# Reordered start-up and interleaved query projection: earlier first weight chunks, activation-table touch, deferred residual scaling

A Trainium2 kernel in raw Bass, reviewed for correctness before it was run.

## The reference

~~~python
import math
import jax, jax.numpy as jnp
from jax import lax
import numpy as np
D_MODEL = 2048
BATCH = 1
SEQ = 256
DEPTH = 2
DEC_BATCH = 8
DEC_SEQ = 8
PAST_LEN = 2048
PAGE_SIZE = 128
N_MIXERS = 2
N_RET_LAYERS = (DEPTH + 1) // 2
N_CONV_LAYERS = DEPTH // 2
N_META = 16
RET_HEADS = 8
RET_DK = D_MODEL // RET_HEADS
RET_DV = 2 * RET_DK
RET_QK = RET_HEADS * RET_DK
RET_V = RET_HEADS * RET_DV
CHUNK = 128
CONV_WIDTH = 3
CONV_E = D_MODEL
ROPE_BASE = 10000.0
LN_EPS = 1e-5
GN_EPS = 1e-6
DEEPNORM_ALPHA = (2.0 * DEPTH) ** 0.25
DEEPNORM_BETA = (8.0 * DEPTH) ** -0.25
kernel_name = "retnet_shortconv_hybrid_step"
def _decay_log():
    return jnp.log1p(-jnp.exp2(-5.0 - jnp.arange(RET_HEADS, dtype=jnp.float32)))
def layer_norm(x, g, b):
    xf = x.astype(jnp.float32)
    mu = jnp.mean(xf, axis=-1, keepdims=True)
    var = jnp.mean(jnp.square(xf - mu), axis=-1, keepdims=True)
    y = (xf - mu) * lax.rsqrt(var + LN_EPS)
    return (y * g.astype(jnp.float32) + b.astype(jnp.float32)).astype(x.dtype)
def rotary(t, pos):
    half = t.shape[-1] // 2
    freqs = ROPE_BASE ** (-jnp.arange(half, dtype=jnp.float32) * 2.0 / t.shape[-1])
    ang = pos.astype(jnp.float32)[:, None] * freqs[None, :]
    cos = jnp.cos(ang).astype(t.dtype)
    sin = jnp.sin(ang).astype(t.dtype)
    t1, t2 = t[..., :half], t[..., half:]
    return jnp.concatenate([t1 * cos - t2 * sin, t1 * sin + t2 * cos], axis=-1)
def retention_chunk(q, k, v, S):
    dt = q.dtype
    L = q.shape[2]
    lg = _decay_log()
    idx = jnp.arange(L, dtype=jnp.float32)
    diff = idx[:, None] - idx[None, :]
    dmask = jnp.exp(jnp.where(diff[None] >= 0, diff[None] * lg[:, None, None], -jnp.inf)).astype(dt)
    q_decay = jnp.exp((idx + 1.0)[None, :] * lg[:, None]).astype(dt)
    k_decay = jnp.exp((L - 1.0 - idx)[None, :] * lg[:, None]).astype(dt)
    s_decay = jnp.exp(L * lg).astype(dt)
    scores = jnp.einsum('bhld,bhmd->bhlm', q, k) * dmask
    out = (jnp.einsum('bhlm,bhmv->bhlv', scores, v)
           + jnp.einsum('bhld,bhdv->bhlv', q, S) * q_decay[:, :, None])
    S_new = S * s_decay[:, None, None] + jnp.einsum('bhmd,bhmv->bhdv', k * k_decay[:, :, None], v)
    return out, S_new
def retention_prompt(q, k, v):
    B = q.shape[0]
    S0 = jnp.zeros((B, RET_HEADS, RET_DK, RET_DV), q.dtype)
    out_meta, S = retention_chunk(q[:, :, :N_META], k[:, :, :N_META], v[:, :, :N_META], S0)
    def to_chunks(t):
        t = t[:, :, N_META:]
        b, h, l, d = t.shape
        return t.reshape(b, h, l // CHUNK, CHUNK, d).transpose(2, 0, 1, 3, 4)
    def step(S, qkv):
        qc, kc, vc = qkv
        o, S = retention_chunk(qc, kc, vc, S)
        return S, o
    S, outs = lax.scan(step, S, (to_chunks(q), to_chunks(k), to_chunks(v)))
    outs = outs.transpose(1, 2, 0, 3, 4).reshape(B, RET_HEADS, -1, RET_DV)
    return jnp.concatenate([out_meta, outs], axis=2), S
def retention_layer(h, pos, w_in, w_out, state):
    B, L, _ = h.shape
    proj = h @ w_in
    q, k, v, g = jnp.split(proj, [RET_QK, 2 * RET_QK, 2 * RET_QK + RET_V], axis=-1)
    q = q.reshape(B, L, RET_HEADS, RET_DK).transpose(0, 2, 1, 3)
    k = k.reshape(B, L, RET_HEADS, RET_DK).transpose(0, 2, 1, 3)
    v = v.reshape(B, L, RET_HEADS, RET_DV).transpose(0, 2, 1, 3)
    q = rotary(q, pos) * jnp.asarray(RET_DK ** -0.5, q.dtype)
    k = rotary(k, pos)
    if state is None:
        y, S_new = retention_prompt(q, k, v)
    else:
        y, S_new = retention_chunk(q, k, v, state.astype(q.dtype))
    yf = y.astype(jnp.float32)
    mu = jnp.mean(yf, axis=-1, keepdims=True)
    var = jnp.mean(jnp.square(yf - mu), axis=-1, keepdims=True)
    yn = ((yf - mu) * lax.rsqrt(var + GN_EPS)).astype(h.dtype)
    yn = yn.transpose(0, 2, 1, 3).reshape(B, L, RET_V)
    return (jax.nn.silu(g) * yn) @ w_out, S_new
def conv_layer(h, w_in, conv_w, w_out, state):
    L = h.shape[1]
    proj = h @ w_in
    b_gate, c_gate, v, z = jnp.split(proj, 4, axis=-1)
    u = c_gate * v
    if state is None:
        up = jnp.pad(u, ((0, 0), (CONV_WIDTH - 1, 0), (0, 0)))
    else:
        up = jnp.concatenate([state.astype(u.dtype), u], axis=1)
    conv = sum(conv_w[j] * up[:, j:j + L] for j in range(CONV_WIDTH))
    new_state = up[:, -(CONV_WIDTH - 1):]
    return (jax.nn.silu(z) * b_gate * conv) @ w_out, new_state
def setup_inputs(seed: int = 0) -> dict:
    key = jax.random.key(seed)
    ks = jax.random.split(key, 13)
    f32 = jnp.float32
    x_prompt = jax.random.normal(ks[0], (BATCH, SEQ, D_MODEL), f32)
    x_sample = jax.random.normal(ks[1], (DEC_BATCH, DEC_SEQ, D_MODEL), f32)
    gam = 1.0 - np.exp2(-5.0 - np.arange(RET_HEADS, dtype=np.float32))
    s_scale = jnp.asarray((1.0 / (1.0 - gam)) ** 0.5, f32)[None, None, :, None, None]
    state_ret = jax.random.normal(ks[2], (N_RET_LAYERS, DEC_BATCH, RET_HEADS, RET_DK, RET_DV), f32) * s_scale
    state_conv = jax.random.normal(ks[3], (N_CONV_LAYERS, DEC_BATCH, CONV_WIDTH - 1, CONV_E), f32)
    meta = jax.random.normal(ks[4], (N_META, D_MODEL), f32)
    w_ret_in = jax.random.normal(ks[5], (N_RET_LAYERS, D_MODEL, 2 * RET_QK + 2 * RET_V), f32) * D_MODEL ** -0.5
    w_ret_out = (jax.random.normal(ks[6], (N_RET_LAYERS, RET_V, D_MODEL), f32)
                 * (2.0 / (RET_V + D_MODEL)) ** 0.5 * DEEPNORM_BETA)
    w_conv_in = jax.random.normal(ks[7], (N_CONV_LAYERS, D_MODEL, 4 * CONV_E), f32) * D_MODEL ** -0.5
    conv_w = jax.random.normal(ks[8], (N_CONV_LAYERS, CONV_WIDTH, CONV_E), f32) * CONV_WIDTH ** -0.5
    w_conv_out = (jax.random.normal(ks[9], (N_CONV_LAYERS, CONV_E, D_MODEL), f32)
                  * (2.0 / (CONV_E + D_MODEL)) ** 0.5 * DEEPNORM_BETA)
    ln_g = 1.0 + 0.02 * jax.random.normal(ks[10], (DEPTH, D_MODEL), f32)
    ln_b = 0.02 * jax.random.normal(ks[11], (DEPTH, D_MODEL), f32)
    return {"x_prompt": x_prompt, "x_sample": x_sample, "state_ret": state_ret, "state_conv": state_conv,
            "meta": meta, "w_ret_in": w_ret_in, "w_ret_out": w_ret_out, "w_conv_in": w_conv_in,
            "conv_w": conv_w, "w_conv_out": w_conv_out, "ln_g": ln_g, "ln_b": ln_b}
def reference(x_prompt, x_sample, state_ret, state_conv, meta, w_ret_in, w_ret_out,
              w_conv_in, conv_w, w_conv_out, ln_g, ln_b):
    B = x_prompt.shape[0]
    xp = jnp.concatenate(
        [jnp.broadcast_to(meta[None].astype(x_prompt.dtype), (B, N_META, D_MODEL)), x_prompt], axis=1)
    xs = x_sample
    pos_p = jnp.arange(N_META + x_prompt.shape[1], dtype=jnp.int32)
    pos_s = PAST_LEN + jnp.arange(x_sample.shape[1], dtype=jnp.int32)
    alpha = jnp.asarray(DEEPNORM_ALPHA, xp.dtype)
    ret_p, ret_s, conv_p, conv_s = [], [], [], []
    for i in range(DEPTH):
        j = i // N_MIXERS
        if i % N_MIXERS == 0:
            mp, sp = retention_layer(xp, pos_p, w_ret_in[j], w_ret_out[j], None)
            ms, ss = retention_layer(xs, pos_s, w_ret_in[j], w_ret_out[j], state_ret[j])
            ret_p.append(sp)
            ret_s.append(ss)
        else:
            mp, sp = conv_layer(xp, w_conv_in[j], conv_w[j], w_conv_out[j], None)
            ms, ss = conv_layer(xs, w_conv_in[j], conv_w[j], w_conv_out[j], state_conv[j])
            conv_p.append(sp)
            conv_s.append(ss)
        xp = layer_norm(alpha * xp + mp, ln_g[i], ln_b[i])
        xs = layer_norm(alpha * xs + ms, ln_g[i], ln_b[i])
    y_prompt = xp[:, N_META:]
    y_sample = xs
    return (y_prompt, y_sample, jnp.stack(ret_p), jnp.stack(ret_s), jnp.stack(conv_p), jnp.stack(conv_s))
_drawn_inputs = setup_inputs
def setup_inputs(seed=0):
    import zlib
    import numpy as np
    out = dict(_drawn_inputs(seed))
    spreads = {}
    factors = {}
    for name, (base, spread) in spreads.items():
        noise = np.random.default_rng([zlib.crc32(name.encode()), seed]).standard_normal(out[name].shape)
        drawn = base * np.exp(spread * noise) if base else spread * noise
        out[name] = __import__('jax').numpy.asarray(drawn.astype(out[name].dtype))
    for name, factor in factors.items():
        out[name] = (out[name] * factor).astype(out[name].dtype)
    return out
~~~

## The kernel before

This version passed the check below.

Parts that the change does not touch are left out, as marked.

~~~python
import math
from contextlib import ExitStack
import numpy as np
import concourse.bass as bass
from concourse import mybir
F32 = mybir.dt.float32
F32R = mybir.dt.float32r
ALU = mybir.AluOpType
ACT = mybir.ActivationFunctionType
P = 128
D = 2048
KT = D // P
SEQ, META, NB, DSEQ, PAST = 256, 16, 8, 8, 2048
NSAMP = NB * DSEQ
PROMPT = META + SEQ
T = PROMPT + NSAMP
WIDTH = 3
CUT = META - (WIDTH - 1)
N = T - CUT
NOUT = N - (WIDTH - 1)
NP_ = PROMPT - CUT
HEADS, DK, DV = 8, 256, 512
DKB, DVB = DK // P, DV // P
ALPHA = float(np.float32(4.0 ** 0.25))
LN_EPS, GN_EPS = 1e-5, 1e-6
KEY = [(0, 128), (128, 128), (256, 80)]
QRY = [(0, 128 - CUT), (128 - CUT, 128), (256 - CUT, 80)]
SC = [(0, NP_), (128 - CUT, NP_ - (128 - CUT)), (256 - CUT, 80)]
A_AT = [0, NP_ + NSAMP, NP_ + NSAMP + SC[1][1] + NSAMP]
A_LEN = A_AT[2] + 80
M_AT = [0, SC[0][1], SC[0][1] + SC[1][1]]
QD_AT = M_AT[2] + SC[2][1]
KD_AT = QD_AT + NSAMP
TAB = KD_AT + T
HALF = 1024
WARM = 22
CPH = 32
RAW = 4
SPL = 2
NE = KT
CPE = 8
HEAD_CH = HEADS * CPH
CONV_CH = NE * CPE
OUT_CH = KT * 2
ROWS_U = 10
FIRST, SUMS, SQS, TURN, LESS = 4, KT - 2, (6, KT - 2), 3, (KT, 13)
QS_AT = {5: (0,), 6: (1,), 7: (2,), 10: (3, 4), 11: (5,), 12: (6, 7), 13: (8,), 14: (9, 10), 15: (11,),
         16: (12, 13), 17: (14,), 18: (15,)}
KV_AT = {25: 0, 29: 1, 33: 2, 37: 3}
KU_AT = {26 + t: t for t in range(16)}
EARLY = (4, 9)
XC = 8
KV_NEXT = 2
KV_END, KU_END = {25: 0, 29: 1}, {26: (0,), 27: (1,), 28: (2, 3)}
KV_CONV = {(0, 4): 2, (1, 1): 3}
KU_CONV = {(0, 0): 4, (0, 1): 5, (0, 2): 6, (0, 3): 7, (0, 5): 8, (0, 6): 9, (0, 7): 10, (1, 0): 11,
           (1, 2): 12, (1, 3): 13, (1, 4): 14, (1, 5): 15}
KS_AT = {17: (0, 1, 2), 18: (3, 4, 5), 19: (6, 7), 20: (8, 9), 21: (10, 11)}
VS_AT = {22: (8, 9, 10, 11), 23: (0, 1, 2), 24: (3, 4, 5), 25: (6, 7)}
C_HI = (1, 1, 0, 0), (1, 0, 1, 0)
SA_AT = {5: 0, 7: 1, 12: 2, 14: 3, 16: 4, 17: 5, 18: 6, 20: 7}
def due(table, i, first=False, last=None):
    own = [(0, t) for t in ([table[i]] if i in table else [])] if last is None else [(0, t) for t in last.get(i, ())]
    return own + ([(1, table[i + CPH])] if i + CPH in table and not first else [])
# ... lines 65 to 69 left out
def hybrid_step(nc, x_t, w_head, w_conv, w_cout, s_in, tables, trig, consts, lnp, cw, cs_in,
                y_t, s_prompt, s_out, cs_out):
    ctx = ExitStack()
    with ctx:
        def sb(name, shape, dt=F32):
            return ctx.enter_context(nc.sbuf_tensor(name, [P] + shape, dt))
        def count(name, per=1, credit=0):
            return Count(ctx.enter_context(nc.semaphore(name)), per, credit)
# ... lines 78 to 84 left out
        bank_p = [ctx.enter_context(nc.psum_tensor(f"proj{i}", [P, 512], F32)) for i in range(2)]
        bank_q = ctx.enter_context(nc.psum_tensor("qs", [P, 512], F32))
        bank_r = [ctx.enter_context(nc.psum_tensor(f"side{i}", [P, 512], F32)) for i in range(5)]
# ... lines 88 to 94 left out
        def rb(name, shape, dt=F32):
            return ret.enter_context(nc.sbuf_tensor(name, [P] + shape, dt))
# ... lines 97 to 131 left out
        m_hi, m_lo = sb("m_hi", [NE, NOUT], F32R), sb("m_lo", [NE, NOUT], F32R)
        cwt, csi = sb("conv_w", [NE, WIDTH]), sb("conv_state_in", [NE, NB, 2])
        cso = sb("conv_state_out", [NE, 1 + NB, 2])
        w_j = sb("conv_w_block", [WIDTH])
        c_sb, z_sb, b_z, cv, m_f = (sb(n, [w]) for n, w in (
            ("c_gate", N), ("silu_z", NOUT), ("gate_product", NOUT), ("conv", NOUT), ("m", NOUT)))
        u = sb("u", [NP_ + NB * ROWS_U])
        u_s = u[:, NP_:].rearrange("p (b r) -> p b r", r=ROWS_U)
        cv_s = cv[:, SEQ:].rearrange("p (b r) -> p b r", r=DSEQ)
        con_in, trig_in, ln_in, cw_in = count("con_in"), count("trig_in"), count("ln_in"), count("cw_in")
        x_in = [count(f"x_in{i}") for i in range(XC)]
        x_h, x_l, x_acc = count("x_hi_made"), count("x_lo_made"), count("residual_made")
        warm_set = count("warm_zeros_set")
        half_set, fold_set, touch_set, zero_set = count("minus_half_set"), count("fold_set"), count("touch_set"), count("zeros_set")
        w_in = [count(f"w_in{s}", 16 * CPH // RAW) for s in range(RAW)]
        w_h = count("w_hi_made", CPH)
        w_l = count("w_lo_made", CPH, RAW)
        w_hu, w_lu = count("w_hi_used", CPH, SPL), count("w_lo_used", CPH, SPL)
        o_even = count("out_even_done", 8)
        p_act = count("proj_read_act", 8)
        p_dve = count("proj_read_dve", 20, 2)
        tab_in = count("tab_in")
        q_t, q_rot, q_h, q_l = count("q_temp"), count("q_rotated", 2), count("q_hi_made"), count("q_lo_made")
        qs_t, qz_h, qz_l = count("q_decayed"), count("q_spread_hi"), count("q_spread_lo")
        k_t, k_rot, k_h, k_l = count("k_temp"), count("k_rotated", 2), count("k_hi_made"), count("k_lo_made")
# ... lines 157 to 202 left out
        def conv_done(j, i):
            return j * CPE + (HEAD_CH + SPL + i + 1)
        def out_done(j, i):
            return j * 4 + (HEAD_CH + CONV_CH + SPL + i + 1)
        block = ctx.enter_context(nc.Block())
        def w(src, slot):
            return src[:, slot, :].rearrange("p (k n) -> p k n", k=8)
        @block.sync
        def _(sp):
            def load_chunk(base, r, per, i, src):
                sp.wait_ge(w_l.sem, r * per + (base + i + 1))
                sp.dma_start(w_raw[:, i % RAW, :], src).then_inc(w_in[i % RAW].sem, 16)
            for c in range(XC):
                cs = slice(c * KT // XC, (c + 1) * KT // XC)
                sp.dma_start(acc[:, cs, :], x_t[:, cs, :]).then_inc(x_in[c].sem, 16)
                if c in (1, 3):
                    load_chunk(0, 0, CPH, c // 2, w_head[0, c // 2])
            sp.dma_start(tr[:, :, :], trig).then_inc(trig_in.sem, 16)
            sp.dma_start(con[:, :], consts).then_inc(con_in.sem, 16)
            sp.dma_start(sdec[:, :], tables[0, :, TAB:TAB + HEADS]).then_inc(trig_in.sem, 16)
            sp.dma_start(lnt[:, :, :, :], lnp).then_inc(ln_in.sem, 16)
            def stack_rows(n, hi, lo, of, st, ps, st_in, ps_in):
                c, f = (n // 2, n % 2) if n < 8 else (n - 8, 0)
                rows = hi if C_HI[of][c] else lo
                if n < 8:
                    t0 = META + f * (NSAMP // 2)
                    sp.dma_start(st[c:P:4, f, :].bitcast(F32), rows[t0:t0 + NSAMP // 2, 2, :].bitcast(F32)).then_inc(st_in.sem, 16)
                else:
                    sp.dma_start(ps[META * c:META * c + META, :].bitcast(F32), rows[0:META, 2, :].bitcast(F32)).then_inc(ps_in.sem, 16)
            def head_loads(h, first):
                for i in range(first, CPH):
                    load_chunk(0, h, CPH, i, w_head[h, i])
# ... lines 235 to 237 left out
                        sp.wait_ge(vn_l.sem, vn_l.at(h, 3))
                    for n in KS_AT.get(i, ()):
                        stack_rows(n, k_hi, k_lo, 0, k_st, k_ps, ks_in, kp_in)
                    for n in VS_AT.get(i, ()):
                        stack_rows(n, v_hi, v_lo, 1, v_st, v_ps, vs_in, vp_in)
                    if i in SA_AT:
                        b = SA_AT[i]
                        sp.wait_ge(s_l.sem, s_l.at(h, 2 * b - 2))
                        if b == 0:
                            sp.sem_inc(passed.sem, 1)
                            sp.wait_ge(st_free.sem, st_free.at(h, 0))
                        sp.dma_start(sa[:, b % 2, :, :], s_in[b, h]).then_inc(sa_in[b % 2].sem, 16)
            head_loads(0, 2)
            with sp.Fori(1, HEADS) as h:
                head_loads(h, 0)
            with sp.Fori(0, NE) as j:
                for i in range(CPE):
                    load_chunk(HEAD_CH, j, CPE, i, w_conv[j, i])
            with sp.Fori(0, OUT_CH // 4) as j:
                for i in range(4):
                    load_chunk(HEAD_CH + CONV_CH, j, 4, i, w_cout[j, i])
            groups = [(0, 4), (4, 8), (8, 12), (12, 14), (14, 16)]
            for a, b in groups:
                sp.wait_ge(n_o[1].sem, b)
                sp.dma_start(y_t[:, a:b, :], acc[:, a:b, META:T]).then_inc(y_out.sem, 16)
            sp.wait_ge(y_out.sem, 16 * len(groups))
            sp.wait_ge(cs_st.sem, 16)
        @block.gpsimd
        def _(pool):
# ... lines 267 to 273 left out
            pool.memset(mv[:, :, :], 0.0).then_inc(zero_set.sem, 1)
            pool.wait_ge(x_in[XC - 1].sem, 16)
            pool.dma_start(tab[:, :], tables[0, :, 0:TAB]).then_inc(tab_in.sem, 16)
            for b in range(4):
# ... lines 278 to 311 left out
            def rest_of_states(h, end):
# ... lines 313 to 325 left out
                if not end:
                    reload(h, NB - 1, 1)
            def head(h, first, last):
                if not first:
                    rest_of_states(h, False)
# ... lines 331 to 379 left out
            pool.wait_ge(cs_st.sem, 16)
        @block.scalar
        def _(act):
            def round_chunk(base, r, per, i):
                rounds = per // RAW
                first = base // RAW
                act.wait_ge(w_in[i % RAW].sem, r * (16 * rounds) + 16 * (first + i // RAW + 1))
                act.wait_ge(w_hu.sem, r * per + (base + i + 1))
                act.wait_ge(w_l.sem, r * per + (base + i + 1 - SPL + RAW))
                act.copy(w_hi[:, i % SPL, :], w_raw[:, i % RAW, :]).then_inc(w_h.sem, 1)
            act.sem_inc(st_read.sem, st_read.credit)
            act.wait_ge(touch_set.sem, 1)
            for c in range(XC):
                cs = slice(c * KT // XC, (c + 1) * KT // XC)
                act.wait_ge(x_in[c].sem, 16)
                act.copy(xh[:, cs, :], acc[:, cs, :]).then_inc(x_h.sem, 1)
                if c in (1, 5):
                    round_chunk(0, 0, CPH, c // 4)
            act.wait_ge(zero_set.sem, 1)
            def first_mean(n):
                act.wait_ge(n_first[n].sem, 1)
                act.activation(cols(ln_c, n), bank_q[:, 2 * n:N], ACT.Copy, scale=float(KT // FIRST)).then_inc(n_c[n].sem, 1)
            def square(n, slot, made):
                act.wait_ge(n_x[n].sem, made)
                x = cols(ln_x[:, slot], n)
                act.activation(x, x, ACT.Square).then_inc(n_sq[n].sem, 1)
            def head(h, first, last=False):
                act.activation(gate_touch[:, :], gate_touch[:, :], ACT.Silu).then_inc(gate_set.sem, 1)
                def s_round(t):
                    b = t // 2
                    if t % 2 == 0:
                        act.wait_ge(sa_in[b % 2].sem, h * 64 + 16 * (b // 2 + 1))
                    act.wait_ge(s_q.sem, s_q.at(h, t - 1))
                    act.copy(s_hi[:, t % 2, :], sa[:, b % 2, t % 2, :]).then_inc(s_h.sem, 1)
                def z_round(*js):
                    for j in js:
                        act.wait_ge(z_f.sem, z_f.at(h, j + 1))
                        act.copy(z_hi[:, j, :], tmp[:, j % 2, 0:N]).then_inc(z_h.sem, 1)
                def side(i):
                    if first and i == 2:
                        act.wait_ge(con_in.sem, 16)
                        act.copy(fold[:, :], fold_raw).then_inc(fold_set.sem, 1)
                    if i == 4:
                        act.wait_ge(q_rot.sem, q_rot.at(h, 2))
                        act.copy(q_hi, q_raw).then_inc(q_h.sem, 1)
                        act.wait_ge(qs_t.sem, qs_t.at(h))
                        act.copy(qz_rows[:, :, :, 0:8],
                                 tmp[:, 0, 0:DKB * NSAMP].rearrange("p (d b r) -> p d b r", d=DKB, b=NB)
                                 ).then_inc(qz_h.sem, 1)
                    if i == 8:
                        act.wait_ge(k_rot.sem, k_rot.at(h, 2))
                        act.copy(kt_hi, k_raw).then_inc(k_h.sem, 1)
                    if 10 <= i <= 16 and i % 2 == 0:
                        g = 4 + (i - 10) // 2
                        act.wait_ge(w_lu.sem, w_lu.at(h, 2 * g + 2))
                        act.copy(v_t[:, g - 4, :], bank_p[g % 2][:, 0:T]).then_inc(p_act.sem, 1)
                    if i == 12:
                        for m in range(3):
                            rows = KEY[m][1]
                            src = (bank_r[3][0:rows, 256 * m:256 * m + 256] if m < 2 else bank_r[4][0:rows, 0:256])
                            act.wait_ge(kt_done.sem, kt_done.at(h, m + 1))
                            act.copy(k_hi[0:rows, m, :], src).then_inc(kn_h.sem, 1)
                    if i in (13, 14):
                        for m in ((0, 1), (2,))[i - 13]:
# ... lines 444 to 446 left out
                            rows = KEY[m][1]
                            act.copy(a_hi[0:rows, A_AT[m]:A_AT[m] + n], at[0:rows]).then_inc(a_h.sem, 1)
                    if i == 17:
                        for m in range(3):
                            rows = KEY[m][1]
                            act.wait_ge(vt_done.sem, vt_done.at(h, m + 1))
                            act.copy(v_hi[0:rows, m, :], bank_r[m][0:rows, :]).then_inc(vn_h.sem, 1)
                    if 18 <= i <= 24 and i % 2 == 0:
                        g = 8 + (i - 18) // 2
                        act.wait_ge(w_lu.sem, w_lu.at(h, 2 * g + 2))
                        act.activation(gate[:, g - 8, :], bank_p[g % 2][:, 0:N], ACT.Silu).then_inc(p_act.sem, 1)
                    if i == 19:
                        act.wait_ge(s_q.sem, s_q.at(h, 2 * NB))
                        act.copy(y_f[:, 0, :], bank_q[:, :]).then_inc(yf_h.sem, 1)
                    if i == 24:
                        z_round(3)
                    if i in (23, 24):
                        d = i - 23
                        act.wait_ge(st_done.sem, st_done.at(h, d + 1))
                        act.copy(pst[:, d, :], bank_q[:, :]).then_inc(st_read.sem, 1)
                    if i == 23:
                        z_round(0, 1, 2)
                for i in range(CPH):
                    if i > 1 and i - 1 not in EARLY or i == 1 and not first:
                        round_chunk(0, h, CPH, i)
                    if i in EARLY:
                        round_chunk(0, h, CPH, i + 1)
                    side(i)
                    for t in QS_AT.get(i, ()):
                        s_round(t)
                    if last and i == 29:
                        first_mean(0)
                    if last and i >= 30:
                        for k in range(TURN * (i - 30), TURN * (i - 29)):
                            square(0, k % TURN, k + 1)
                round_chunk(0, h, CPH, CPH)
# ... lines 483 to 485 left out
            head(HEADS - 1, False, True)
            def norm(n, first):
                act.activation(gate_touch[:, :], gate_touch[:, :], ACT.Sqrt).then_inc(gate_set.sem, 1)
                for k in range(first, KT):
                    if n == 0 and k == 9:
                        round_chunk(HEAD_CH, 0, CPE, 1)
                    square(n, k % TURN, k + 1)
                act.wait_ge(n_mean[n].sem, 1)
                act.copy(cols(ln_m, n), bank_r[0][:, 2 * n:N]).then_inc(n_m[n].sem, 1)
                act.wait_ge(n_f[n].sem, 3)
                act.activation(cols(ln_v[:, 1], n), cols(ln_v[:, 0], n), ACT.Sqrt).then_inc(n_sd[n].sem, 1)
# ... lines 497 to 500 left out
            for k in range(KT):
                act.wait_ge(n_s[0].sem, k + 1)
                act.activation(xh[:, k, CUT:T], blk(k), ACT.Identity, bias=lnt[:, 1, 0, k:k + 1]).then_inc(n_h[0].sem, 1)
                if k in (10, 14):
                    round_chunk(HEAD_CH, 0, CPE, k // 4)
            def conv_hi(j):
                act.wait_ge(c_m.sem, c_m.at(j))
                act.copy(m_hi[:, bass.ds(j, 1), :].rearrange("p a n -> p (a n)"), m_f[:, :]).then_inc(c_mh.sem, 1)
            def conv(j, done):
                act.activation(gate_touch[:, :], gate_touch[:, :], ACT.Silu).then_inc(gate_set.sem, 1)
                for i in range(CPE):
                    if i > done:
# ... lines 513 to 517 left out
                    if i == 3:
                        act.wait_ge(w_lu.sem, conv_done(j, 2))
                        act.copy(c_sb[:, :], bank_p[0][:, 0:N]).then_inc(c_c.sem, 1)
                    if i == 6:
                        act.wait_ge(w_lu.sem, conv_done(j, 5))
                        act.activation(z_sb[:, :], bank_p[0][:, 0:NOUT], ACT.Silu).then_inc(c_z.sem, 1)
                round_chunk(HEAD_CH, j, CPE, CPE)
                conv_hi(j)
# ... lines 526 to 545 left out
        @block.vector
        def _(dve):
            f = lambda ap: ap.bitcast(F32)
            TT = dve.tensor_tensor
            def rest_chunk(base, r, per, i):
                dve.wait_ge(w_h.sem, r * per + (base + i + 1))
                dve.wait_ge(w_lu.sem, r * per + (base + i + 1))
                TT(w_lo[:, i % SPL, :], w_raw[:, i % RAW, :], f(w_hi[:, i % SPL, :]), ALU.subtract).then_inc(w_l.sem, 1)
            dve.sem_inc(w_l.sem, w_l.credit)
            dve.sem_inc(p_dve.sem, p_dve.credit)
            dve.sem_inc(s_l.sem, s_l.credit)
            dve.sem_inc(s_new.sem, s_new.credit)
            dve.memset(s_hi[:, 0, :].bitcast(F32), 0.0).then_inc(warm_set.sem, 1)
            dve.memset(gate_touch[:, :], 0.0).then_inc(touch_set.sem, 1)
            for c in range(XC):
                cs = slice(c * KT // XC, (c + 1) * KT // XC)
                dve.wait_ge(x_h.sem, c + 1)
                TT(xl[:, cs, :], acc[:, cs, :], f(xh[:, cs, :]), ALU.subtract).then_inc(x_l.sem, 1)
                if c == 3:
                    rest_chunk(0, 0, CPH, 0)
            rest_chunk(0, 0, CPH, 1)
            for c in range(4):
                dve.wait_ge(x_l.sem, (c + 1) * XC // 4)
                cs = acc[:, 4 * c:4 * c + 4, CUT:T]
                dve.tensor_scalar(cs, cs, ALPHA, None, ALU.mult).then_inc(x_acc.sem, 1)
            dve.wait_ge(x_acc.sem, 4)
            dve.wait_ge(trig_in.sem, 32)
            dve.wait_ge(zero_set.sem, 1)
            add = ALU.add
            def kv_update(h, t, back):
                g, r = t // 4, t % 4
                f, d = g // 2, g % 2
                if d == 0:
                    dve.wait_ge(sb_in[r].sem, sb_in[r].at(h, 16 * (f + 1), back))
                dve.wait_ge(kv_done.sem, kv_done.at(h, g + 1, back))
                dve.wait_ge(sd_set.sem, sd_set.at(h, 1, back))
                s = sb_[:, r, d, :]
                dve.scalar_tensor_tensor(s, s, sd_h[:, :], bank_r[1 + r][:, :], ALU.mult, add).then_inc(s_new.sem, 1)
            def centre(n, k, slot, free):
                if free is not None:
# ... lines 586 to 592 left out
            def head(h, first, last=False):
                def q_or_k(i, bank, raw, t_sem, rot_sem, c0):
                    cos, sin = tr[:, 0, c0:T], tr[:, 1, c0:T]
                    n = T - c0
                    src = bank[:, 0:n]
                    if i == 0:
                        TT(raw[:, 0, :], src, cos, ALU.mult)
                        TT(raw[:, 1, :], src, sin, ALU.mult).then_inc(p_dve.sem, 1)
                    else:
                        TT(tmp[:, 0, 0:n], src, sin, ALU.mult).then_inc(t_sem.sem, 1)
                        TT(tmp[:, 1, 0:n], src, cos, ALU.mult).then_inc(p_dve.sem, 1)
                        dve.wait_ge(t_sem.sem, t_sem.at(h))
                        TT(raw[:, 0, :], raw[:, 0, :], tmp[:, 0, 0:n], ALU.subtract).then_inc(rot_sem.sem, 1)
                        dve.wait_ge(p_dve.sem, p_dve.at(h, 2 if raw is q_raw else 4))
                        TT(raw[:, 1, :], raw[:, 1, :], tmp[:, 1, 0:n], add).then_inc(rot_sem.sem, 1)
                def s_rest(t):
                    b = t // 2
                    dve.wait_ge(s_h.sem, s_h.at(h, t + 1))
                    dve.wait_ge(s_q.sem, s_q.at(h, t - 1))
                    TT(s_lo[:, t % 2, :], sa[:, b % 2, t % 2, :], f(s_hi[:, t % 2, :]), ALU.subtract).then_inc(s_l.sem, 1)
                def out_read(c):
                    for e in range(2):
                        if e == 0:
                            dve.wait_ge(o_even.sem, o_even.at(h, c + 1))
                        else:
                            dve.wait_ge(w_lu.sem, w_lu.at(h, 24 + c + 1))
                        a = acc[:, 2 * c + e, CUT:T]
                        TT(a, a, bank_p[e][:, 0:N], add).then_inc(p_dve.sem, 1)
                def side(i):
                    if i == 2:
                        dve.wait_ge(w_lu.sem, w_lu.at(h, 2))
                        q_or_k(0, bank_p[0], q_raw, q_t, q_rot, CUT)
                    if i == 4:
                        dve.wait_ge(w_lu.sem, w_lu.at(h, 4))
                        q_or_k(1, bank_p[1], q_raw, q_t, q_rot, CUT)
                        dve.wait_ge(tab_in.sem, h * 16 + 16)
                        dve.wait_ge(q_rot.sem, q_rot.at(h, 2))
                        dec = tab[:, QD_AT:QD_AT + NSAMP].unsqueeze(1).to_broadcast([P, DKB, NSAMP])
                        qs = tmp[:, 0, 0:DKB * NSAMP].rearrange("p (d n) -> p d n", d=DKB)
                        TT(qs, q_raw[:, :, NP_:N], dec, ALU.mult).then_inc(qs_t.sem, 1)
                        dve.wait_ge(q_h.sem, q_h.at(h))
                        TT(q_lo, q_raw, f(q_hi), ALU.subtract).then_inc(q_l.sem, 1)
                        dve.wait_ge(qz_h.sem, qz_h.at(h))
# ... lines 636 to 639 left out
                    if i == 6:
                        dve.wait_ge(w_lu.sem, w_lu.at(h, 6))
                        q_or_k(0, bank_p[0], k_raw, k_t, k_rot, 0)
                    if i == 8:
                        dve.wait_ge(w_lu.sem, w_lu.at(h, 8))
                        q_or_k(1, bank_p[1], k_raw, k_t, k_rot, 0)
                        dve.wait_ge(k_h.sem, k_h.at(h))
                        TT(kt_lo, k_raw, f(kt_hi), ALU.subtract).then_inc(k_l.sem, 1)
                    if i == 9:
                        dve.wait_ge(k_rot.sem, k_rot.at(h, 2))
                        dec = tab[:, KD_AT:KD_AT + T].unsqueeze(1).to_broadcast([P, DKB, T])
                        TT(k_dec, k_raw, dec, ALU.mult).then_inc(k_d.sem, 1)
                    if i == 12:
                        for m in range(3):
# ... lines 654 to 658 left out
                    if i in (13, 14):
                        ms = ((0, 1), (2,))[i - 13]
                        for m in ms:
# ... lines 662 to 665 left out
                            TT(tmp[0:rows, m % 2, 0:n], bank[0:rows, 0:n], tab[0:rows, M_AT[m]:M_AT[m] + n],
                               ALU.mult).then_inc(a_f.sem, 1)
                        for m in ms:
                            rows, n = KEY[m][1], SC[m][1]
# ... lines 670 to 690 left out
                    if i == 20:
                        dve.wait_ge(y_ag.sem, y_ag.at(h, 3))
                        dve.tensor_scalar(gvar[:, :], mv[:, :, 1], GN_EPS, None, add).then_inc(y_ve.sem, 1)
                    if i == 21:
                        dve.wait_ge(y_rs.sem, y_rs.at(h))
                        for t in range(3):
                            rows = QRY[t][1]
                            dve.tensor_scalar(y_n[0:rows, t, :], bank_r[t][0:rows, :], mv[0:rows, t, 0:1],
                                              rstd[0:rows, t:t + 1], ALU.subtract, ALU.mult).then_inc(y_nm.sem, 1)
                    if i in (23, 24):
                        for j in range(3) if i == 23 else (3,):
                            dve.wait_ge(yt_done.sem, yt_done.at(h, j + 1))
                            dve.wait_ge(p_act.sem, p_act.at(h, 5 + j))
                            if j >= 2:
                                dve.wait_ge(z_l.sem, z_l.at(h, j - 1))
                            TT(tmp[:, j % 2, 0:N], bank_r[j % 3][:, 0:N], gate[:, j, :], ALU.mult).then_inc(z_f.sem, 1)
                            dve.wait_ge(z_h.sem, z_h.at(h, j + 1))
                            TT(z_lo[:, j, :], tmp[:, j % 2, 0:N], f(z_hi[:, j, :]), ALU.subtract).then_inc(z_l.sem, 1)
                    if i >= 25:
                        out_read(i - 25)
                    for back, t in due(KU_AT, i, first, KU_END if last else None):
                        kv_update(h, t, back)
                for i in range(CPH):
                    if i == 24:
                        side(i)
                        rest_chunk(0, h, CPH, i)
                    else:
                        if i > 1 or i == 1 and not first:
                            rest_chunk(0, h, CPH, i)
                        side(i)
                    for t in QS_AT.get(i, ()):
                        s_rest(t)
                    if last and i >= 29:
                        centre_blocks(0, range(TURN * (i - 29), TURN * (i - 28)))
                if last:
                    centre_blocks(0, range(9, 14))
                else:
                    rest_chunk(0, h, CPH, CPH)
                out_read(7)
            head(0, True)
# ... lines 731 to 733 left out
            def norm(n):
# ... lines 735 to 741 left out
                dve.wait_ge(n_f[n].sem, 1)
                TT(v[0], v[1], v[1], ALU.mult).then_inc(n_f[n].sem, 1)
                dve.wait_ge(n_f[n].sem, 2)
                dve.wait_ge(n_qp[n].sem, KT - SQS[n])
# ... lines 746 to 759 left out
                for k in range(KT):
# ... lines 761 to 764 left out
                    dve.scalar_tensor_tensor(blk(k, n), blk(k, n), lnt[:, 0, n, k:k + 1], v[2], ALU.mult,
                                             ALU.mult).then_inc(n_s[n].sem, 1)
                    if n == 0 and k >= 1:
                        rest(k - 1)
# ... lines 769 to 849 left out
        def _(pe):
# ... lines 851 to 891 left out
            def head(h, first, last=False):
# ... lines 893 to 900 left out
                def side(i):
# ... lines 902 to 942 left out
                    if i in (22, 23):
# ... lines 944 to 951 left out
                        for m in range(2):
                            three(bank_q[:, :], k_hi[:, m, c], k_lo[:, m, c], v_hi[:, m, :], v_lo[:, m, :], m == 0, False)
                        mm(bank_q[:, :], k_ps[:, c], v_ps[:, :], start=False, stop=True).then_inc(st_done.sem, 1)
                    for t in QS_AT.get(i, ()):
                        b, d = t // 2, t % 2
# ... lines 957 to 980 left out
                def out(i):
# ... lines 982 to 984 left out
                    def hi_rows(e):
# ... lines 986 to 988 left out
                        else:
                            pe.wait_ge(p_dve.sem, p_dve.at(h, g - 9))
                        for k in range(DVB):
                            if c == 0 and e == 0:
# ... lines 993 to 995 left out
                        if e == 1:
                            x.then_inc(w_hu.sem, 1)
                    def lo_rows(e):
                        pe.wait_ge(w_l.sem, w_l.at(h, i + 1))
                        for k in range(DVB):
                            x = mm(bank_p[e][:, 0:N], wl[:, k, P * e:P * e + P], z_hi[:, k, :], start=False, stop=(k == DVB - 1))
                        x.then_inc((o_even if e == 0 else w_lu).sem, 1)
                    pe.wait_ge(w_h.sem, w_h.at(h, i + 1))
                    hi_rows(0)
                    if c == 0:
                        hi_rows(1)
                        lo_rows(0)
                    else:
                        lo_rows(0)
                        hi_rows(1)
                    lo_rows(1)
                for i in range(24):
                    g, kept = i // 2, i < 4 or i >= 16
                    if i % 2 == 0:
                        if g < 2:
                            pe.wait_ge(p_dve.sem, p_dve.at(h, g - 1))
                        elif g < 6:
                            pe.wait_ge(p_dve.sem, p_dve.at(h, g - 1))
                        else:
                            pe.wait_ge(p_act.sem, p_act.at(h, g - 5))
                    c0, k0 = (CUT if kept else 0), 8 * (i % 2)
                    def ready(k):
                        pe.wait_ge(x_l.sem, (k0 + k) * XC // KT + 1)
                    proj(0, h, CPH, i, bank_p[g % 2], T - c0, lambda k: xh[:, k0 + k, c0:T],
                         lambda k: xl[:, k0 + k, c0:T], i % 2 == 0, i % 2 == 1, ready if first and i < 2 else None)
                    side(i)
                for i in range(24, CPH):
                    out(i)
                    side(i)
                    if last and i == 28:
                        first_mean(0)
            head(0, True)
            for h in range(1, HEADS - 1):
                head(h, False)
            head(HEADS - 1, False, True)
            def norm(n, early=False):
                mean, sq = bank_r[0][:, 2 * n:N], bank_q[:, 2 * n:N]
                def squares(ks):
                    for k in ks:
                        pe.wait_ge(n_sq[n].sem, k + 1)
                        mm(sq, ones, cols(ln_x[:, k % TURN], n), start=False, stop=(k == KT - 1)).then_inc(n_qp[n].sem, 1)
                def means(ks):
                    for k in ks:
# ... lines 1044 to 1063 left out
            norm(0)
            def conv(j, at, first):
                def group(i):
                    return (0, 1, 0, 1, 0, 0, 1, 1)[i], 8 * (0, 0, 1, 1, 0, 1, 0, 1)[i]
                for i in range(CPE):
                    bank, k0 = group(i)
                    bank, c0 = bank_p[bank], (CUT if i < 4 else META)
                    if i in (0, 1, 4, 6) and not (first and i < 4):
# ... lines 1072 to 1077 left out
                        if i == 6:
                            pe.wait_ge(c_v.sem, c_v.at(j, 2))
                    def ready(k):
                        pe.wait_ge(n_l[0].sem, k0 + k + 1)
                    proj(HEAD_CH, at, CPE, i, bank, T - c0, lambda k: xh[:, k0 + k, c0:T],
                         lambda k: xl[:, k0 + k, c0:T], i in (0, 1, 4, 6), i in (2, 3, 5, 7),
# ... lines 1084 to 1090 left out
            def out_conv(j, first=False):
                for i in range(4):
                    g, k0 = i // 2, 8 * (i % 2)
                    if i % 2 == 0 and not first:
                        pe.wait_ge(o_read.sem, o_read.at(j, g - 1))
                    def ready(k):
                        pe.wait_ge(c_ml.sem, k0 + k + 1)
                    proj(HEAD_CH + CONV_CH, j, 4, i, bank_p[g % 2], NOUT, lambda k: m_hi[:, k0 + k, :],
                         lambda k: m_lo[:, k0 + k, :], i % 2 == 0, i % 2 == 1, ready if first and i < 2 else None)
# ... lines 1100 to 1112 left out
def head_tables():
    pos = np.concatenate([np.arange(PROMPT), np.tile(PAST + np.arange(DSEQ), NB)]).astype(np.float32)
# ... lines 1115 to 1139 left out
def kernel(x_prompt, x_sample, state_ret, state_conv, meta, w_ret_in, w_ret_out,
# ... lines 1141 to 1143 left out
    A = np.asarray
    tables, trig, con = head_tables()
    x = np.concatenate([A(meta), A(x_prompt)[0], A(x_sample).reshape(NSAMP, D)], 0)
    def blocks(wm, rows):
        k, c = wm.shape
        t = wm.reshape(k // (rows * P), rows, P, c // P, P)
        return t.transpose(3, 0, 2, 1, 4).reshape(c // P, k // (rows * P), P, rows * P)
    w_in = A(w_ret_in)[0]
    qk = HEADS * DK
    b = blocks(w_in, 8)
    nq, nv = qk // P, HEADS * DVB
    parts = []
    for at, n in ((0, DKB), (nq, DKB), (2 * nq, DVB), (2 * nq + nv, DVB)):
        parts.append(b[at:at + HEADS * n].reshape(HEADS, n * 2, P, HALF))
    wo = A(w_ret_out)[0].reshape(HEADS, DVB, P, KT // 2, 2 * P).transpose(0, 3, 2, 1, 4)
    parts.append(wo.reshape(HEADS, 8, P, HALF))
    w_head = np.concatenate(parts, 1)
    bc = blocks(A(w_conv_in)[0], 8).reshape(4, NE, 2, P, HALF)
    w_conv = np.stack([bc[1][:, 0], bc[2][:, 0], bc[1][:, 1], bc[2][:, 1],
                       bc[3][:, 0], bc[3][:, 1], bc[0][:, 0], bc[0][:, 1]], 1)
    w_cout = blocks(A(w_conv_out)[0], 8).reshape(OUT_CH // 4, 4, P, HALF)
    ins = {
        "x_t": x.reshape(T, KT, P).transpose(2, 1, 0),
        "w_head": w_head, "w_conv": w_conv, "w_cout": w_cout,
        "s_in": A(state_ret)[0].reshape(NB, HEADS, DKB, P, DV).transpose(0, 1, 3, 2, 4),
        "tables": tables, "trig": trig, "consts": con,
# ... lines 1170 to 1179 left out
    aps = {k: nc.dram_tensor(k, v.shape, F32, kind="ExternalInput").ap() for k, v in ins.items()}
    aps |= {k: nc.dram_tensor(k, s, F32, kind="ExternalOutput").ap() for k, s in outs.items()}
# ... lines 1182 to 1189 left out
~~~

## The change

The change shortens the time before the tensor engine does useful work. Weight chunk 0 is loaded ahead of the activations, chunks 1 and 2 are threaded between the activation loads, chunk 3 follows the last of them, and an early copy touch brings in the ACT table while the DMAs are in flight. The query projection now alternates its two output banks, so both column blocks consume the first half of the contraction before either needs the second half, and the host packing is transposed to match. Scaling the residual by ALPHA moves out of the prologue into quieter DVE slots of head 0, and the warm-up drops from 22 to 18 matmuls.

~~~diff
--- before.py
+++ after.py
@@ -32,9 +32,10 @@
 QD_AT = M_AT[2] + SC[2][1]
 KD_AT = QD_AT + NSAMP
 TAB = KD_AT + T
 HALF = 1024
-WARM = 22
+WARM = 18
+SCALE_AT = (15, 16, 21, 22)
 CPH = 32
 RAW = 4
 SPL = 2
 NE = KT
@@ -140,9 +141,9 @@
         cv_s = cv[:, SEQ:].rearrange("p (b r) -> p b r", r=DSEQ)
         con_in, trig_in, ln_in, cw_in = count("con_in"), count("trig_in"), count("ln_in"), count("cw_in")
         x_in = [count(f"x_in{i}") for i in range(XC)]
         x_h, x_l, x_acc = count("x_hi_made"), count("x_lo_made"), count("residual_made")
-        warm_set = count("warm_zeros_set")
+        warm_set, copy_touch = count("warm_zeros_set"), count("copy_table_touched")
         half_set, fold_set, touch_set, zero_set = count("minus_half_set"), count("fold_set"), count("touch_set"), count("zeros_set")
         w_in = [count(f"w_in{s}", 16 * CPH // RAW) for s in range(RAW)]
         w_h = count("w_hi_made", CPH)
         w_l = count("w_lo_made", CPH, RAW)
@@ -211,12 +212,13 @@
         def _(sp):
             def load_chunk(base, r, per, i, src):
                 sp.wait_ge(w_l.sem, r * per + (base + i + 1))
                 sp.dma_start(w_raw[:, i % RAW, :], src).then_inc(w_in[i % RAW].sem, 16)
+            load_chunk(0, 0, CPH, 0, w_head[0, 0])
             for c in range(XC):
                 cs = slice(c * KT // XC, (c + 1) * KT // XC)
                 sp.dma_start(acc[:, cs, :], x_t[:, cs, :]).then_inc(x_in[c].sem, 16)
-                if c in (1, 3):
+                if c in (2, 5, 7):
                     load_chunk(0, 0, CPH, c // 2, w_head[0, c // 2])
             sp.dma_start(tr[:, :, :], trig).then_inc(trig_in.sem, 16)
             sp.dma_start(con[:, :], consts).then_inc(con_in.sem, 16)
             sp.dma_start(sdec[:, :], tables[0, :, TAB:TAB + HEADS]).then_inc(trig_in.sem, 16)
@@ -246,9 +248,9 @@
                         if b == 0:
                             sp.sem_inc(passed.sem, 1)
                             sp.wait_ge(st_free.sem, st_free.at(h, 0))
                         sp.dma_start(sa[:, b % 2, :, :], s_in[b, h]).then_inc(sa_in[b % 2].sem, 16)
-            head_loads(0, 2)
+            head_loads(0, 4)
             with sp.Fori(1, HEADS) as h:
                 head_loads(h, 0)
             with sp.Fori(0, NE) as j:
                 for i in range(CPE):
@@ -388,14 +390,15 @@
                 act.wait_ge(w_l.sem, r * per + (base + i + 1 - SPL + RAW))
                 act.copy(w_hi[:, i % SPL, :], w_raw[:, i % RAW, :]).then_inc(w_h.sem, 1)
             act.sem_inc(st_read.sem, st_read.credit)
             act.wait_ge(touch_set.sem, 1)
+            act.copy(gate_touch[:, :], gate_touch[:, :]).then_inc(copy_touch.sem, 1)
             for c in range(XC):
                 cs = slice(c * KT // XC, (c + 1) * KT // XC)
                 act.wait_ge(x_in[c].sem, 16)
                 act.copy(xh[:, cs, :], acc[:, cs, :]).then_inc(x_h.sem, 1)
-                if c in (1, 5):
-                    round_chunk(0, 0, CPH, c // 4)
+                if c in (0, 3):
+                    round_chunk(0, 0, CPH, c // 3)
             act.wait_ge(zero_set.sem, 1)
             def first_mean(n):
                 act.wait_ge(n_first[n].sem, 1)
                 act.activation(cols(ln_c, n), bank_q[:, 2 * n:N], ACT.Copy, scale=float(KT // FIRST)).then_inc(n_c[n].sem, 1)
@@ -466,9 +469,9 @@
                         act.copy(pst[:, d, :], bank_q[:, :]).then_inc(st_read.sem, 1)
                     if i == 23:
                         z_round(0, 1, 2)
                 for i in range(CPH):
-                    if i > 1 and i - 1 not in EARLY or i == 1 and not first:
+                    if i and i - 1 not in EARLY and not (first and i < 2):
                         round_chunk(0, h, CPH, i)
                     if i in EARLY:
                         round_chunk(0, h, CPH, i + 1)
                     side(i)
@@ -554,22 +557,18 @@
             dve.sem_inc(w_l.sem, w_l.credit)
             dve.sem_inc(p_dve.sem, p_dve.credit)
             dve.sem_inc(s_l.sem, s_l.credit)
             dve.sem_inc(s_new.sem, s_new.credit)
+            dve.memset(gate_touch[:, :], 0.0).then_inc(touch_set.sem, 1)
             dve.memset(s_hi[:, 0, :].bitcast(F32), 0.0).then_inc(warm_set.sem, 1)
-            dve.memset(gate_touch[:, :], 0.0).then_inc(touch_set.sem, 1)
             for c in range(XC):
+                if c in (0, 2):
+                    rest_chunk(0, 0, CPH, c // 2)
                 cs = slice(c * KT // XC, (c + 1) * KT // XC)
                 dve.wait_ge(x_h.sem, c + 1)
                 TT(xl[:, cs, :], acc[:, cs, :], f(xh[:, cs, :]), ALU.subtract).then_inc(x_l.sem, 1)
-                if c == 3:
-                    rest_chunk(0, 0, CPH, 0)
-            rest_chunk(0, 0, CPH, 1)
-            for c in range(4):
-                dve.wait_ge(x_l.sem, (c + 1) * XC // 4)
-                cs = acc[:, 4 * c:4 * c + 4, CUT:T]
-                dve.tensor_scalar(cs, cs, ALPHA, None, ALU.mult).then_inc(x_acc.sem, 1)
-            dve.wait_ge(x_acc.sem, 4)
+                if c in (3, 4):
+                    rest_chunk(0, 0, CPH, c - 1)
             dve.wait_ge(trig_in.sem, 32)
             dve.wait_ge(zero_set.sem, 1)
             add = ALU.add
             def kv_update(h, t, back):
@@ -618,10 +617,16 @@
                             dve.wait_ge(w_lu.sem, w_lu.at(h, 24 + c + 1))
                         a = acc[:, 2 * c + e, CUT:T]
                         TT(a, a, bank_p[e][:, 0:N], add).then_inc(p_dve.sem, 1)
                 def side(i):
-                    if i == 2:
-                        dve.wait_ge(w_lu.sem, w_lu.at(h, 2))
+                    if first and i in SCALE_AT:
+                        c = SCALE_AT.index(i)
+                        cs = acc[:, 4 * c:4 * c + 4, CUT:T]
+                        dve.tensor_scalar(cs, cs, ALPHA, None, ALU.mult).then_inc(x_acc.sem, 1)
+                    if first and i == 24:
+                        dve.wait_ge(x_acc.sem, 4)
+                    if i == 3:
+                        dve.wait_ge(w_lu.sem, w_lu.at(h, 3))
                         q_or_k(0, bank_p[0], q_raw, q_t, q_rot, CUT)
                     if i == 4:
                         dve.wait_ge(w_lu.sem, w_lu.at(h, 4))
                         q_or_k(1, bank_p[1], q_raw, q_t, q_rot, CUT)
@@ -714,9 +719,9 @@
                     if i == 24:
                         side(i)
                         rest_chunk(0, h, CPH, i)
                     else:
-                        if i > 1 or i == 1 and not first:
+                        if i and not (first and i < 4):
                             rest_chunk(0, h, CPH, i)
                         side(i)
                     for t in QS_AT.get(i, ()):
                         s_rest(t)
@@ -1008,22 +1013,43 @@
                     else:
                         lo_rows(0)
                         hi_rows(1)
                     lo_rows(1)
-                for i in range(24):
+                def first_pairs():
+                    for pair in ((0, 1), (2, 3)):
+                        for i in pair:
+                            wh, wl, k0 = w(w_hi, i % SPL), w(w_lo, i % SPL), 8 * (i // 2)
+                            pe.wait_ge(w_h.sem, w_h.at(0, i + 1))
+                            for k in range(8):
+                                pe.wait_ge(x_h.sem, (k0 + k) * XC // KT + 1)
+                                mm(bank_p[i % 2][:, 0:N], wh[:, k, :], xh[:, k0 + k, CUT:T], start=(i < 2 and k == 0), stop=False)
+                            pe.wait_ge(w_l.sem, w_l.at(0, i + 1))
+                            for k in range(7):
+                                mm(bank_p[i % 2][:, 0:N], wl[:, k, :], xh[:, k0 + k, CUT:T], start=False, stop=False)
+                        for i in pair:
+                            wh, wl, k0 = w(w_hi, i % SPL), w(w_lo, i % SPL), 8 * (i // 2)
+                            for k in range(8):
+                                pe.wait_ge(x_l.sem, (k0 + k) * XC // KT + 1)
+                                x = mm(bank_p[i % 2][:, 0:N], wh[:, k, :], xl[:, k0 + k, CUT:T], start=False, stop=False)
+                            x.then_inc(w_hu.sem, 1)
+                            mm(bank_p[i % 2][:, 0:N], wl[:, 7, :], xh[:, k0 + 7, CUT:T], start=False,
+                               stop=(i >= 2)).then_inc(w_lu.sem, 1)
+                            side(i)
+                if first:
+                    first_pairs()
+                for i in range(4 if first else 0, 24):
                     g, kept = i // 2, i < 4 or i >= 16
-                    if i % 2 == 0:
-                        if g < 2:
-                            pe.wait_ge(p_dve.sem, p_dve.at(h, g - 1))
-                        elif g < 6:
+                    bank, half = (i % 2, i // 2) if i < 4 else (g % 2, i % 2)
+                    if i < 2:
+                        pe.wait_ge(p_dve.sem, p_dve.at(h, i - 1))
+                    elif i >= 4 and i % 2 == 0:
+                        if g < 6:
                             pe.wait_ge(p_dve.sem, p_dve.at(h, g - 1))
                         else:
                             pe.wait_ge(p_act.sem, p_act.at(h, g - 5))
-                    c0, k0 = (CUT if kept else 0), 8 * (i % 2)
-                    def ready(k):
-                        pe.wait_ge(x_l.sem, (k0 + k) * XC // KT + 1)
-                    proj(0, h, CPH, i, bank_p[g % 2], T - c0, lambda k: xh[:, k0 + k, c0:T],
-                         lambda k: xl[:, k0 + k, c0:T], i % 2 == 0, i % 2 == 1, ready if first and i < 2 else None)
+                    c0, k0 = (CUT if kept else 0), 8 * half
+                    proj(0, h, CPH, i, bank_p[bank], T - c0, lambda k: xh[:, k0 + k, c0:T],
+                         lambda k: xl[:, k0 + k, c0:T], half == 0, half == 1)
                     side(i)
                 for i in range(24, CPH):
                     out(i)
                     side(i)
@@ -1153,9 +1179,12 @@
     b = blocks(w_in, 8)
     nq, nv = qk // P, HEADS * DVB
     parts = []
     for at, n in ((0, DKB), (nq, DKB), (2 * nq, DVB), (2 * nq + nv, DVB)):
-        parts.append(b[at:at + HEADS * n].reshape(HEADS, n * 2, P, HALF))
+        part = b[at:at + HEADS * n].reshape(HEADS, n, 2, P, HALF)
+        if at == 0:
+            part = part.transpose(0, 2, 1, 3, 4)
+        parts.append(part.reshape(HEADS, n * 2, P, HALF))
     wo = A(w_ret_out)[0].reshape(HEADS, DVB, P, KT // 2, 2 * P).transpose(0, 3, 2, 1, 4)
     parts.append(wo.reshape(HEADS, 8, P, HALF))
     w_head = np.concatenate(parts, 1)
     bc = blocks(A(w_conv_in)[0], 8).reshape(4, NE, 2, P, HALF)
~~~

## The check

The check is the build for the chip, then a run in the instruction-level simulator with its race detector on. The run must end, and the outputs must be finite and agree with the reference within bounds. The ways it can end:

A. it passes
B. a data race: two accesses to the same memory (SBUF, PSUM or DRAM) that nothing orders, a PSUM bank conflict among them
C. a semaphore race: a wait that different increments can meet, or an increment or clear that is not ordered with a wait and can change what the wait sees
D. deadlock or hang: instructions wait on each other for ever, whether the build finds the cycle, the simulator stops, or the run times out
E. NaN or inf turns up in an output or on the way
F. wrong values: finite, but they differ from the reference by more than the check allows
G. a read of memory that was never written or still holds another tile's data, or an access out of bounds
H. the build refuses the kernel: no space, an operand or instruction that the hardware rules do not allow, or a check of the builder such as low-precision accumulation
I. the chip stops the program with an error

## The review, before the run

**Query packing and banks.** The transposed packing gives chunk `i` column block `i % 2` and contraction half `i // 2`. This matches `bank, half = (i % 2, i // 2)` and `first_pairs`. Each bank starts on half 0 and stops on half 1. N is 322 columns, which fits one bank. `first_pairs` covers all three products: eight wh·xh, 7+1 wl·xh and eight wh·xl.

**Bank reuse.** `p_dve` has 20 increments per head and a credit of 2.
- Chunk 0 waits `at(h, -1)`, the last even `out_read`.
- Chunk 1 waits `at(h, 0)`, the last odd `out_read`.
- Chunk 4 waits `at(h, 1)`, the bank 0 read now in `side(3)`. That read waits `w_lu.at(h, 3)`, which is chunk 2, the last to write bank 0.
- `side(4)` waits chunk 3 for bank 1.

These are safe.

**Chunk pipeline.**
- SP loads chunks 0–3 on the `w_l` credit of 4, and `head_loads(0, 4)` continues without a gap or a repeat.
- ACT rounds 0 and 1 in the prologue and 2 onward in `head`.
- DVE makes rests 0–3 in the prologue and skips `i < 4`.
- Rest 2 needs `w_h` 3. That needs `w_hu` 3, so PE must finish chunk 0, which needs `x_l` 4. DVE has issued four `x_l` increments before rest 2.
- Rest 3 needs `w_lu` 4, meaning chunk 1 done, which needs nothing later.
- The second pair needs `x_l` up to 8. DVE reaches it after rest 3.

No cycle was found. Slot reuse is covered: `w_hi` by `w_hu` and `w_l`, `w_lo` by `w_lu`, `w_raw` by `w_l`.

**Residual scaling.** At i = 15, 16, 21 and 22 DVE rewrites `acc` in place. ACT's reads are closed by `x_h` 8. DVE's own reads are closed through PE, which waited `x_l` 8 before the chunks whose `w_lu` DVE awaited. The `x_acc` wait at i = 24 precedes the first `out_read` at 25.

**KV updates.** `side(2)` and `side(3)` of later heads still get their `kv_done` from PE `side(1)`. Moving q to `side(3)` makes no cycle.

**The activation touch (least trusted).** ACT now runs `act.copy(gate_touch[:, :], gate_touch[:, :]).then_inc(copy_touch.sem, 1)`. Its next access to that tile is in `head(0, True)`: `act.activation(gate_touch[:, :], gate_touch[:, :], ACT.Silu)`. The Silu reads and rewrites what the copy wrote. No visible line waits on `copy_touch`.

An indirect path would need an intervening ACT wait that depends on the copy finishing:
- The `x_in` and `w_in` waits are met by DMAs that SP issues on credits alone.
- `w_hu` ≥ 1 and ≥ 2 are met by PE's credit of 2.
- `w_l` ≥ 3 and ≥ 4 are met by DVE's credit of 4.
- `zero_set` comes from a Pool memset.

None of these depends on ACT's copy. Earlier pairs of touches were at least a head, a norm or a conv block apart, with cross-engine waits between them. This pair has only program order.

The kernel treats program order as insufficient elsewhere. `q_or_k` waits `t_sem` before DVE reads its own `tmp`. The old prologue waited `x_l` before DVE overwrote `acc`. `x_acc` appears to exist only for a DVE self-wait. The Trainium skill's page on DVE perf modes likewise says that a same-engine read-after-write needs a semaphore, and gives a ScalarE result read back stale. A detector that orders accesses only by semaphores will report read-after-write and write-after-write on `gate_touch`. It would pass only if ACT's program order counts as ordering.

**Smaller risks.** The new `proj` call drops its last argument, so it relies on a default in code not shown. One extra semaphore should fit. Numerically the same products are summed in a different order.

Chances: A 0.33, B 0.57, C 0.02, D 0.03, E 0.005, F 0.015, G 0.01, H 0.015, I 0.005.

Forecast: B.

## The result

The version failed with a data race.

~~~text
RaceCondition: Single-core race (core 0)
READ(table_touch) without proper synchronization with prior op WRITE(table_touch) which is Activation instruction #1, but this READ is only synchronized with Activation instructions through #0.
Prior Instruction I-1123 : ACT TensorCopy wait:S[touch_set]>=1 out=[dt.float32@table_touch_set:[[1, 128], [1, 1]]] in=[dt.float32@table_touch_set:[[1, 128], [1, 1]]]  update:S[copy_table_touched]++1
Current Instruction I-1149 : ACT Activation wait:S[zeros_set]>=1 out=[dt.float32@table_touch_set:[[1, 128], [1, 1]]] in=[dt.float32@table_touch_set:[[1, 128], [1, 1]], 0, 1, 0] func=ActivationFunctionType.Silu  update:S[gate_set]++1
~~~

## The repair

A later version passed the same check. Against the failing version:

~~~diff
--- before.py
+++ after.py
@@ -393,18 +393,19 @@
             act.wait_ge(touch_set.sem, 1)
             act.copy(gate_touch[:, :], gate_touch[:, :]).then_inc(copy_touch.sem, 1)
             for c in range(XC):
                 cs = slice(c * KT // XC, (c + 1) * KT // XC)
                 act.wait_ge(x_in[c].sem, 16)
                 act.copy(xh[:, cs, :], acc[:, cs, :]).then_inc(x_h.sem, 1)
                 if c in (0, 3):
                     round_chunk(0, 0, CPH, c // 3)
             act.wait_ge(zero_set.sem, 1)
+            act.wait_ge(copy_touch.sem, 1)
             def first_mean(n):
                 act.wait_ge(n_first[n].sem, 1)
                 act.activation(cols(ln_c, n), bank_q[:, 2 * n:N], ACT.Copy, scale=float(KT // FIRST)).then_inc(n_c[n].sem, 1)
             def square(n, slot, made):
                 act.wait_ge(n_x[n].sem, made)
                 x = cols(ln_x[:, slot], n)
                 act.activation(x, x, ACT.Square).then_inc(n_sq[n].sem, 1)
             def head(h, first, last=False):
                 act.activation(gate_touch[:, :], gate_touch[:, :], ACT.Silu).then_inc(gate_set.sem, 1)
~~~

## Why

**The fault.** The change adds a copy to ACT's prologue that reads and writes one small tile in place: `act.copy(gate_touch[:, :], gate_touch[:, :]).then_inc(copy_touch.sem, 1)`. ACT's next access to that tile opens head 0: `act.activation(gate_touch[:, :], gate_touch[:, :], ACT.Silu).then_inc(gate_set.sem, 1)`. It reads what the copy wrote and writes it again. The copy increments `copy_touch`, but no wait on that semaphore is shown, and the tool found no other ordering.

**Order of events.** DVE's memset of the tile increments `touch_set`. ACT waits for it and issues the copy, which is the tool's I-1123 with `wait:S[touch_set]>=1` and `update:S[copy_table_touched]++1`. ACT then issues eight `xh` copies and two weight rounds, waits on `zero_set`, and reaches the Silu. That is I-1149, with `wait:S[zeros_set]>=1`.

The checker asks whether some wait between the two proves that the copy has ended. None does:

- `x_in` and `w_in` are raised by SP's DMAs. SP's chunk loads 0 to 3 need `w_l` from 1 to 4, and DVE's `dve.sem_inc(w_l.sem, w_l.credit)` supplies 4 at once.
- The two prologue rounds wait for `w_l` at 3 and 4 (`i + 1 - SPL + RAW` with i = 0 and 1). The same credit meets both.
- They also wait for `w_hu` at 1 and 2, which `count("w_hi_used", CPH, SPL)` marks as a credit of 2.
- `zero_set` comes from Pool's memset of `mv`.

None of these counts rests on an increment that follows ACT's copy. The message says so: the READ "is only synchronized with Activation instructions through #0", while the WRITE is instruction #1. ACT's program order did not count as ordering.

The earlier version had no such pair. Its first touch was head 0's Silu, which read the memset's data after `act.wait_ge(touch_set.sem, 1)`. Later Silu and Sqrt touches lie a phase apart. That version passed.

**The repair.** It adds one line, `act.wait_ge(copy_touch.sem, 1)`, after the `zero_set` wait and before head 0's Silu. The increment is attached to the copy itself, so it stands for that copy's completion, and one copy makes exactly one increment. The wait orders both the Silu's read and its overwrite after the copy's write. It supplies the missing order, so it is a cure and not a way round the check. It sits behind ten later ACT copies, so the early table touch stays where the change put it.

Nothing else differs between the failing and the passing version. The new chunk order, `first_pairs`, the transposed packing, the deferred ALPHA scaling, `WARM = 18` and the swapped memsets are therefore not at fault.

**Not settled.** The tool stopped at the read. Whether it would have reported the write-after-write on the same tile is not shown, though the same wait covers it. Giving the early copy a scratch tile of its own should also remove the pair; not run.

## On a chip

Harm on a chip is unlikely: the code puts ten ACT copies between the two touches, and the memset, the copy and Silu at zero should all leave zero, so even a stale read should see the same value. The ordering gap is of a real kind, since the Trainium skill's page "VectorE: DVE Perf Modes" reports stale same-engine reads between consecutive operations without a semaphore, and says that one intervening DVE operation removes them. No chip run is shown, and nothing shown measures this spacing on ScalarE.

## The review in hindsight

The review named the line and chose the right letter. The step that decided it was the search for an indirect path: it listed every ACT wait between the copy and the Silu and found that "None of these depends on ACT's copy." The tool's "through #0" says the same.

It left a third of the chance on passing because "It would pass only if ACT's program order counts as ordering." The code it cited already weighed against that: `q_or_k` waits on `t_sem` before DVE reads its own `tmp`, and DVE waits on its own `x_acc`. The semaphore `copy_touch`, made for one increment with no wait shown, was a weaker sign, since `gate_set` shows no wait in the printed code either and the earlier version passed.

One real flaw: it cited the skill's measured stale reads as support but left out that one intervening DVE operation removes them, while ten ACT copies stand between these touches. That bears on harm on a chip, not on the forecast.

## What to carry to other kernels

When a change adds a second access to a tile on the same engine, TensorE apart, and one of the two writes, even a dummy touch of a scratch tile, find the wait or the explicit drain that proves the first access has ended; this race detector did not accept ACT's program order. Follow each wait in between back to its source: one met by a DMA, or by another engine's starting credit or memset, that rests neither on an increment of the earlier instruction nor on an increment that follows it, says nothing about it. For every new semaphore, look for its wait as well as its increment.
